# A change to a kernel

A Trainium2 kernel in raw Bass. Each change is traced through the code before it is run; then its result is given, and at the end why.

## The inputs

From the reference program:

~~~python
D_MODEL = 2048
BATCH = 1
SEQ = 256
DEPTH = 2
CHUNK = 64
N_MIXERS = 2
N_A = (DEPTH + 1) // 2
N_B = DEPTH // 2
RMS_EPS = 1e-6
A_HEAD = 64
A_HEADS = D_MODEL // A_HEAD
A_DECAY_LORA = max(32, int(round(1.8 * D_MODEL ** 0.5 / 32)) * 32)
A_AAA_LORA = max(32, int(round(1.8 * D_MODEL ** 0.5 / 32)) * 32)
A_MV_LORA = max(32, int(round(1.3 * D_MODEL ** 0.5 / 32)) * 32)
A_GATE_LORA = max(32, int(round(0.6 * D_MODEL ** 0.8 / 32)) * 32)
A_GN_EPS = A_HEAD * 1e-5
B_HEADS = 16
B_HEAD_DIM = 128
B_KV_RANK = 512
B_IDX_HEADS = 8
B_IDX_DIM = 128
TOPK_MAX = 256
Q_BLOCK = 128
B_Q_W = B_HEADS * B_HEAD_DIM
B_QI_W = B_IDX_HEADS * B_IDX_DIM
B_IN_W = B_Q_W + B_KV_RANK + B_QI_W + B_IDX_DIM + B_IDX_HEADS
B_SCALE = B_HEAD_DIM ** -0.5
B_IDX_W_SCALE = (B_IDX_HEADS ** -0.5) * (B_IDX_DIM ** -0.5)
D_FF = ((8 * D_MODEL // 3 + 255) // 256) * 256
kernel_name = 'hybrid_rwkv7_dsa_adaln_encoder'
~~~

The reference program's inputs, by name, type and shape:

~~~text
x: float32 [1, 256, 2048]
c: float32 [1, 2048]
ada_w: float32 [2, 2048, 12288]
ada_b: float32 [2, 12288]
a_mu: float32 [1, 6, 2048]
a_w_rkv: float32 [1, 3, 2048, 2048]
a_w0: float32 [1, 2048]
a_w1: float32 [1, 2048, 96]
a_w2: float32 [1, 96, 2048]
a_a0: float32 [1, 2048]
a_a1: float32 [1, 2048, 96]
a_a2: float32 [1, 96, 2048]
a_v0: float32 [0, 2048]
a_v1: float32 [0, 2048, 64]
a_v2: float32 [0, 64, 2048]
a_g1: float32 [1, 2048, 256]
a_g2: float32 [1, 256, 2048]
a_k_k: float32 [1, 2048]
a_k_a: float32 [1, 2048]
a_r_k: float32 [1, 32, 64]
a_ln_w: float32 [1, 2048]
a_ln_b: float32 [1, 2048]
a_w_o: float32 [1, 2048, 2048]
b_w_in: float32 [1, 2048, 3720]
b_kv_norm: float32 [1, 512]
b_kidx_norm: float32 [1, 128]
b_w_uk: float32 [1, 16, 128, 512]
b_w_uv: float32 [1, 16, 512, 128]
b_w_o: float32 [1, 2048, 2048]
f_w1: float32 [2, 2048, 5632]
f_w3: float32 [2, 2048, 5632]
f_w2: float32 [2, 5632, 2048]
final_norm: float32 [2048]
~~~

## The kernel

This version passes the check below. Parts that the changes do not touch are left out, as marked.

~~~python
from contextlib import ExitStack
import concourse.bass as bass
from concourse import mybir
P = 128
T = 256
D = 2048
KT = D // P
FF = 5632
FT = FF // P
HD = 64
C = 64
NC = T // C
COLS = 256
UK = 4
UNIT = UK * COLS
RAW, SPL = 8, 4
EARLY = 8
ADA_FIRST = 48
DEC = -0.6065306597126334
NEG = -3.0e38
TAKEN = -3.3e38
BAR = -1.0e30
TOPK = 64
HEADS, KVR, IH = 16, 512, 8
IDX_SCALE = (IH ** -0.5) * (128 ** -0.5)
# ... lines 26 to 31 stand in the diff
ACT = mybir.ActivationFunctionType
AX = mybir.AxisListType.X
MUL, ADD, SUB, MAX = ALU.mult, ALU.add, ALU.subtract, ALU.max
PV_MU, PV_W0, PV_A0, PV_KK, PV_KA, PV_RK, PV_LNW, PV_LNB, PV_FN = 0, 96, 112, 128, 144, 160, 176, 192, 208
PV_ADA, PV_KVN, PV_KIN, PV_N = 224, 416, 420, 421
# ... lines 37 to 42 left out
def chunks(ap):
    return ap.rearrange("p (c t) -> p c t", c=NC)
# ... lines 45 to 65 left out
class Normed:
    def __init__(self, prog, shift, scale):
        self.p, self.shift, self.scale = prog, shift, scale
# ... lines 69 to 86 left out
        at = 16 * self.scale + k
        p.nc.vector.scalar_tensor_tensor(p.nt[:, k % 4, :], p.x[:, k, :], p.mod[:, at:at + 1], p.rstd[:], MUL,
                                         MUL).then_inc(p.s("normed"), 1)
    def high(self, act, k):
        p = self.p
        act.wait_ge(p.s("normed"), self.t0 + k + 1)
        at = 16 * self.shift + k
        p.nc.scalar.activation(p.act_hi[:, k, :], p.nt[:, k % 4, :], ACT.Identity, bias=p.mod[:, at:at + 1]).then_inc(p.s("act_hi"), 1)
    def low(self, dve, k):
        p = self.p
        dve.wait_ge(p.s("act_hi"), self.a0 + k + 1)
        at = 16 * self.shift + k
        p.nc.vector.scalar_tensor_tensor(p.act_lo[:, k, :], p.nt[:, k % 4, :], p.mod[:, at:at + 1],
                                         p.act_hi[:, k, :].bitcast(F32), ADD, SUB).then_inc(p.s("act_ready"), 1)
class Mixed:
# ... lines 102 to 112 left out
    def m1(self, act, k, c):
# ... lines 114 to 116 left out
        p.nc.scalar.activation(p.m1[:, c % 2:c % 2 + 1, :], p.hpad[:, bass.ds(k, 1), 1:T + 1], ACT.Copy,
                               scale=p.omu[:, bass.ds(k + 16 * self.mu, 1)]).then_inc(p.s("mix_m1"), 1)
# ... lines 119 to 135 left out
    def low(self, dve, k, c=None):
# ... lines 137 to 139 left out
        p.nc.vector.tensor_tensor(self.lo[:, bass.ds(k, 1), :], p.mixf[:, c:c + 1, :], self.hi[:, bass.ds(k, 1), :].bitcast(F32),
                                  SUB).then_inc(p.s("act_ready"), 1)
# ... lines 142 to 155 left out
class MixedWhole:
# ... lines 157 to 159 left out
    def act_one(self, act, mu, k, step, c):
        p = self.p
        act.wait_ge(p.s("mixed"), step + (self.m0 - 1))
        p.nc.scalar.activation(p.m1[:, c % 2:c % 2 + 1, :], p.hpad[:, bass.ds(k, 1), 1:T + 1], ACT.Copy,
                               scale=p.omu[:, bass.ds(k + 16 * mu, 1)]).then_inc(p.s("mix_m1"), 1)
# ... lines 165 to 198 left out
class AddGated(Evac):
# ... lines 200 to 229 left out
    def scaled(self, act, m):
        p = self.p
        p.nc.scalar.activation(p.fin[:, bass.ds(m, 1), :], p.x[:, bass.ds(m, 1), :], ACT.Copy,
                               scale=p.pv[:, bass.ds(m + PV_FN, 1)]).then_inc(p.s("out_scaled"), 1)
# ... lines 234 to 272 left out
class Glu(Evac):
# ... lines 274 to 287 left out
    def dve(self, dve, i, g, used):
# ... lines 289 to 292 left out
        else:
# ... lines 294 to 302 left out
            nc.vector.tensor_tensor(p.hid_lo[:, bass.ds(i * 2, 2), :], p.hf[:], p.hid_hi[:, bass.ds(i * 2, 2), :].bitcast(F32),
                                    SUB).then_inc(s("hid_lo"), 1)
# ... lines 305 to 327 left out
class Linear:
# ... lines 329 to 341 left out
        self.stretches, at = [], 0
# ... lines 343 to 424 left out
        at = 1 if self.order or s0 == 0 else 0
# ... lines 426 to 514 left out
    def tensor(self, pe):
# ... lines 516 to 534 left out
        def body(i, starts=False, ends=False):
            for g in range(2):
                pe.wait_ge(s(f"group_taken{g}"), i + (self.c0 + 1))
                for q in range(self.begun if starts and g == 0 else 0, 4):
# ... lines 539 to 544 left out
                    p.multiply(u, kt, kt * q, 4 * kt, COLS, ((0, P), (P, 2 * P)), self.act_src,
                               (2 * g, 2 * g + 1), "tile_done" if ends and u == 7 else None).then_inc(s("unit_used"), 1)
        at = 0
# ... lines 548 to 560 left out
class Loras:
# ... lines 562 to 572 left out
        I = prog.i
# ... lines 574 to 579 left out
    def place(self, n):
        if n < self.taken_first:
            return n % 8
        return (1, 2, 3, 5, 6, 7)[(n - self.taken_first) % 6]
    def user_before(self, n):
        earlier = [m for m in range(n) if self.place(m) == self.place(n)]
# ... lines 586 to 591 left out
    def sync_rest(self, sp, units):
        p, s = self.p, self.p.s
        for u in units:
            sp.wait_ge(s("lora_out"), 1 + max(n for n, (q, t) in enumerate(self.groups) if self.unit(q, t) == u))
            p.load_unit(sp, u, self.following["source"](0, u))
# ... lines 597 to 613 left out
        p, nc, s, ps = self.p, self.p.nc, self.p.s, self.p.ps
# ... lines 615 to 645 left out
    def product(self, pe, n):
        p, nc, s, ps = self.p, self.p.nc, self.p.s, self.p.ps
# ... lines 648 to 655 left out
        for b in range(2):
# ... lines 657 to 660 left out
            else:
                for kk in range(2):
                    last = nc.tensor.matmul(o, p.raw[:, u, kk * 512 + m * P:kk * 512 + (m + 1) * P],
                                            p.lhid[:, 2 + kk, :], start=kk == 0, stop=kk == 1)
        last.then_inc(s("lora_out"), 1)
    def tensor(self, pe):
        p, nc, s, ps = self.p, self.p.nc, self.p.s, self.p.ps
        for n, units, kt, cols, banks, done in self.inner:
            for u in units:
# ... lines 670 to 676 left out
                for b, bank in enumerate(banks):
                    width = min(cols, P)
                    for kk in range(kt):
                        last = nc.tensor.matmul(ps[0:width, bank, 0:T], w[:, kk, b * P:b * P + width], p.lmix[n][:, k0 + kk, :],
                                                start=k0 + kk == 0, stop=k0 + kk == KT - 1)
# ... lines 682 to 684 left out
        for g in range(2):
            pe.wait_ge(s(f"group_taken{g}"), self.c0 + 1)
        for n in range(self.taken_first):
# ... lines 688 to 694 stand in the diff
        prog.mods_made += KT
        prog.pairs += 4
        prog.cgs += 1
# ... lines 698 to 707 left out
        p, s, I = self.p, self.p.s, self.p.i
# ... lines 709 to 733 left out
    def pool(self, pool):
# ... lines 735 to 738 left out
            ins.then_inc(s("made"), 1)
            count[0] += 1
        def wait():
# ... lines 742 to 748 stand in the diff
                                     pattern=[[-1, P]], channel_multiplier=1))
        assert count[0] == self.ident_made
        wait()
        for h in range(2):
            made(nc.gpsimd.memset(p.blk[h * HD:(h + 1) * HD, h * HD:(h + 1) * HD], 1.0))
# ... lines 754 to 762 left out
        select(q["B"][:], p.blk[:], ALU.is_gt, 0, [[1, P]], -1)
        select(q["F"][:], p.blk[:], ALU.is_ge, 0, [[1, P]], -1)
        made(nc.gpsimd.tensor_scalar(q["E"][:], q["F"][:], -1.0, None, MUL))
        wait()
        select(q["A2"][:], p.blk[:], ALU.is_gt, 0, [[-1, P]], 1)
        select(q["A1"][:], q["A2"][:], ALU.is_gt, 0, [[-1, P]], 1)
        within(q["A1"], 32)
        made(nc.gpsimd.tensor_tensor(q["A2"][:], q["A2"][:], q["A1"][:], SUB))
# ... lines 771 to 794 left out
    def m1(self, act, q, k):
# ... lines 796 to 798 left out
        at = 16 * self.inputs[q][0] + k
        p.nc.scalar.activation(p.m1[:, n % 2, :], p.hpad[:, k, 1:T + 1], ACT.Copy, scale=p.omu[:, at:at + 1]).then_inc(p.s("mix_m1"), 1)
# ... lines 801 to 806 left out
        at = PV_MU + 16 * self.inputs[q][0] + k
# ... lines 808 to 813 left out
    def low(self, dve, k):
        p = self.p
        dve.wait_ge(p.s("act_hi"), k + 1)
        p.nc.vector.tensor_tensor(self.inputs[1][1][:, k, 1, :], p.mixf[:, k % 4, :], self.inputs[1][1][:, k, 0, :].bitcast(F32),
                                  SUB).then_inc(p.s("act_ready"), 1)
    def modulated(self, act, k):
# ... lines 820 to 823 left out
        p.nc.scalar.activation(h, h, ACT.Identity, scale=p.mod[:, 16 + k:17 + k], bias=p.mod[:, k:k + 1]).then_inc(p.s("modulated"), 1)
    def scalar(self, act):
# ... lines 826 to 834 left out
        act.wait_ge(s("made"), self.all_made)
# ... lines 836 to 852 left out
    def vector(self, dve):
# ... lines 854 to 858 left out
        def biased(k):
            dve.wait_ge(s("ada_added"), 2 * k + 2)
            both = p.mod[:, 0:2 * KT].rearrange("p (q k) -> p q k", q=2)[:, :, k]
            bias = p.pv[:, PV_ADA:PV_ADA + 2 * KT].rearrange("p (q k) -> p q k", q=2)[:, :, k]
            nc.vector.tensor_tensor(both, both, bias, ADD).then_inc(s("mod_ready"), 1)
# ... lines 864 to 884 left out
        dve.wait_ge(s("made"), self.all_made)
# ... lines 886 to 907 left out
    def tensor(self, pe):
        p, nc, s = self.p, self.p.nc, self.p.s
        src = self.inputs[0][1]
        pe.wait_ge(s("made"), self.ident_made)
# ... lines 912 to 932 left out
class Attention:
# ... lines 934 to 963 left out
    def sync(self, sp):
# ... lines 965 to 969 left out
        def more(n):
# ... lines 971 to 988 left out
    def inverse(self, act, n, side, scale, dst):
        p, nc, s = self.p, self.p.nc, self.p.s
        act.wait_ge(s("isq_summed"), n + 1)
        nc.scalar.activation(dst, p.ps[:, 3, side], ACT.Ln, scale=scale, bias=p.cst[:, 0:1]).then_inc(s("iln"), 1)
        act.wait_ge(s("iln"), n + 1)
        nc.scalar.activation(dst, dst, ACT.Exp, scale=-0.5).then_inc(s("irstd"), 1)
# ... lines 995 to 1001 left out
    def relu(self, act, n):
# ... lines 1003 to 1007 left out
        p.nc.scalar.activation(p.rel[:, n % 4, 0:w], self.score_bank(n), ACT.Relu).then_inc(s("relu"), 1)
    def score_bank(self, n):
        return self.p.ps[:, (4, 5, 6, 3)[n % 4], 0:self.width[self.jobs[n][0]]]
    def exps(self, act, k):
# ... lines 1012 to 1014 left out
        for qt in range(2):
            last = nc.scalar.activation(lgf[:, self.parts[qt]], lgf[:, self.parts[qt]], ACT.Exp, bias=st[:, 2 + qt:3 + qt],
                                        scale=ATT_SCALE, accum_out=st[:, 4 + qt:5 + qt])
        last.then_inc(s("exps"), 1)
    def scalar(self, act):
        p, nc, s, ps = self.p, self.p.nc, self.p.s, self.p.ps
# ... lines 1021 to 1094 left out
    def remainder(self, dve, k):
        p, s = self.p, self.p.s
        dve.wait_ge(s("o_hi"), k + 1)
        p.nc.vector.tensor_tensor(p.hid_lo[:, k:k + 1, :], p.ps[:, 3:4, 0:T],
                                  p.hid_hi[:, k:k + 1, :].bitcast(F32), SUB).then_inc(s("o_lo"), 1)
    def vector(self, dve):
        p, nc, s, ps = self.p, self.p.nc, self.p.s, self.p.ps
# ... lines 1102 to 1127 left out
        for qt in range(2):
            nc.vector.memset(p.sco[0:HD, qt, width[qt] - C:width[qt]], NEG).then_inc(s("limited"), 1)
# ... lines 1130 to 1216 left out
    def tensor(self, pe):
        p, nc, s, ps = self.p, self.p.nc, self.p.s, self.p.ps
# ... lines 1219 to 1235 left out
        nc.tensor.matmul(ps[:, 3, T:2 * T], p.ones[:], p.isq[:, 4, :], start=True, stop=True).then_inc(s("isq_summed"), 1)
# ... lines 1237 to 1292 left out
class Program:
# ... lines 1294 to 1314 left out
    def s(self, name):
        if name not in self.sems:
            self.sems[name] = self.nc.alloc_semaphore(name)
        return self.sems[name]
# ... lines 1319 to 1325 left out
    def layout(self):
        nc = self.nc
        at = [16512]
        def place(name, shape, dt=F32, offset=None):
            size = 4
            for n in shape[1:]:
                size *= n
            if offset is None:
                offset = at[0]
                at[0] += (size + 31) // 32 * 32
            t = nc.alloc_sbuf_tensor_at(name, shape, dt, offset=offset)
            return t, offset
# ... lines 1338 to 1344 stand in the diff
        self.x, _ = place("x", [P, KT, T])
        self.ada_ring, _ = place("ada_ring", [P, 2, D])
        self.aout = nc.alloc_sbuf_tensor_at("aout", [P, KT, T], F32, offset=at[0] - 2 * D * 4)
        self.silu, _ = place("silu", [P, D])
        self.hid, o_hid = place("hid", [P, KT, 2, T], F32R)
        self.hid_hi, self.hid_lo = self.hid[:, :, 0, :], self.hid[:, :, 1, :]
        o_hid2 = o_hid + KT * T * 4
        square = lambda name: place(name, [P, P])[0]
        self.ident, self.ones, self.blk = square("ident"), square("ones"), square("blk")
        head = lambda name: place(name, [P, HD])[0]
        self.ident64, self.minus64, self.m_D = head("ident64"), head("minus64"), head("m_D")
        self.centre64 = head("centre64")
        two = lambda name: place(name, [P, 2, HD])[0]
        self.m_XE, self.m_BF, self.m_A = two("m_XE"), two("m_BF"), two("m_A")
        self.carry, _ = place("carry", [P, T])
        self.pv, _ = place("pv", [P, PV_N])
# ... lines 1361 to 1367 stand in the diff
        assert at[0] <= 229368, at[0]
        v = lambda name, shape, off, dt=F32: place(name, shape, dt, off)[0]
        self.squares_in = v("squares_in", [P, KT, T], o_act)
        self.sigmoids = v("sigmoids", [P, D], o_hid)
        self.first_mix = v("first_mix", [P, KT, T], o_act)
        more = v("first_ring", [P, 2, D], o_split + 4 * SPL * UNIT)
        self.first_ring = [self.ada_ring[:, 0, :], self.ada_ring[:, 1, :], more[:, 0, :], more[:, 1, :]]
        self.square = {n: v(f"square_{n}", [P, P], o_act2 + 512 * k) for k, n in enumerate(("Xd", "D", "A1", "A2", "B", "F", "E"))}
# ... lines 1376 to 1392 left out
        self.R = []
        def rw(name, shape):
            size = 4
            for n in shape[1:]:
                size *= n
            t = v(name, shape, o[0])
            o[0] += size
            return t
        arrived = [rw(f"in{j}", [P, 5, T]) for j in range(2)]
        for j in range(2):
            b = {"in": arrived[j]}
            for n in ("rho_al", "rho_al_kept"):
                b[n] = rw(f"{n}{j}", [P, NC, 2, HD])
            b["bon"] = [rw(f"bon{q}_{j}", [P, T]) for q in range(2)]
            for n in ("XE", "BF"):
                b[n] = rw(f"{n}{j}", [P, NC, 2, HD])
            for n in ("A", "DX2", "DX4", "D8B", "VK"):
                if j == 0 and n == "DX2":
                    self.lhid = v("lhid", [P, 4, T], o[0])
# ... lines 1412 to 1418 stand in the diff
            b["Pi_end"] = rw(f"Pi_end{j}", [P, 8])
            self.R.append(b)
        assert o[0] <= o_u + 28736, (o[0], o_u + 28736)
# ... lines 1422 to 1434 left out
        self.ps = self.ctx.enter_context(nc.psum_tensor("ps", [P, 8, 512], F32))
# ... lines 1436 to 1462 left out
    def split_lo(self, dve, i, u, s0, n):
        dve.wait_ge(self.s("hi_ready"), i * 8 + (s0 + u + 1))
        self.nc.vector.tensor_tensor(self.wlo[:, u % SPL, 0:n], self.raw[:, u, 0:n],
                                     self.whi[:, u % SPL, 0:n].bitcast(F32), SUB).then_inc(self.s("unit_split"), 1)
# ... lines 1467 to 1474 left out
        for kk, pair in parts:
# ... lines 1476 to 1512 left out
        at = slice(16 * piece, 16 * piece + 16)
# ... lines 1514 to 1527 left out
    def rstd_from_sums(self, act, n0):
        nc, s = self.nc, self.s
        act.wait_ge(s("sum_square"), n0 + 1)
        nc.scalar.activation(self.rstd[:], self.ps[:, 6, 0:T], ACT.Ln, scale=1.0 / D, bias=self.cst[:, 0:1]).then_inc(s("ln_ms"), 1)
        act.wait_ge(s("ln_ms"), n0 + 1)
        nc.scalar.activation(self.rstd[:], self.rstd[:], ACT.Exp, scale=-0.5).then_inc(s("rstd"), 1)
    def together(self, *phases):
        with self.nc.Block(no_gpsimd_drain=not any(p.has_pool for p in phases)) as block:
            @block.sync
            def _(sp):
# ... lines 1538 to 1540 left out
            def _(act):
# ... lines 1542 to 1544 left out
            def _(dve):
# ... lines 1546 to 1548 left out
            def _(pe):
                for p in phases:
                    p.tensor(pe)
            if any(p.has_pool for p in phases):
                @block.gpsimd
                def _(pool):
# ... lines 1555 to 1557 left out
    def rwkv(self, loras):
        nc, s, ps, R = self.nc, self.mixing_sem, self.ps, self.R
        H = (slice(0, HD), slice(HD, P))
        LEFT, RIGHT = slice(0, T), slice(T, 2 * T)
# ... lines 1562 to 1565 left out
        def bank(j, b, side=LEFT):
            return ps[:, 4 * j + b, side]
# ... lines 1568 to 1577 left out
        L = KT // 2
# ... lines 1579 to 1584 left out
        def at(eng, i, name, j):
            wait(eng, name, i * 2 + (j + 1 + one(name)))
        def past(eng, i, name):
            wait(eng, name, i * 2 + one(name))
        def past2(eng, i, name):
            wait(eng, name, i * 2 + (one(name) - 2))
        def place(n):
            return self.ada_ring[:, n // 2 % 2, (n % 2) * W:(n % 2 + 1) * W]
# ... lines 1593 to 1596 left out
        def sync(sp):
# ... lines 1598 to 1608 left out
            def tiles(i):
                for j in range(2):
                    for n in ("bon", "vb", "kka"):
# ... lines 1612 to 1614 left out
            def gates(i):
                for j in range(2):
                    past(sp, i, "yg")
                    sp.dma_start(R[j]["g"][:], self.scr[5, bass.ds(i * 2 + j, 1)].rearrange("m p t -> p (m t)")).then_inc(s(f"g_loaded{j}"), 16)
            def body(i, more):
                ada(i, 6, 7)
                ada(i + 1, 0, 1, 2, 3)
                if more:
# ... lines 1623 to 1625 left out
            loras.projections_stored(sp)
            for j in range(2):
                projected(0, j)
            loras.first_stored(sp)
            for j in range(2):
                low_rank(0, j)
            loras.all_stored(sp)
            ada(0, 0, 1, 2, 3)
# ... lines 1634 to 1643 stand in the diff
            def copy(name, dst, src, scale=1.0):
                nc.scalar.activation(dst, src, ACT.Copy, scale=scale).then_inc(s(name), 1)
            def col(i, first, j):
                return self.pv[:, bass.ds(i * 2 + (first + j), 1)]
            def prep_v(i):
                for j in range(2):
                    b = R[j]
                    act.wait_ge(s(f"in_loaded{j}"), i * 32 + 32)
                    past(act, i, "ka")
                    nc.scalar.activation(b["q1"][:], b["in"][:, 1, :], ACT.Copy, scale=col(i, PV_KK, j)).then_inc(s("q1"), 1)
                for j in range(2):
                    at(act, i, "q1", j)
                    nc.scalar.activation(R[j]["kk"][:], R[j]["q1"][:], ACT.Square).then_inc(s("sq"), 1)
            def prep_values(i):
                for j in range(2):
                    past(act, i, "VK")
                    copy("vb", R[j]["vb"][:], R[j]["in"][:, 2, :])
            def prep_exp(i):
                for j in range(2):
# ... lines 1663 to 1676 stand in the diff
            def take_y(i):
                for j in range(2):
                    at(act, i, "Yp", j)
                    past(act, i, "yg")
                    b = R[j]
                    if j == 0:
                        nc.scalar.activation(b["yc"][:], bank(j, 0), ACT.Copy).then_inc(s("y0"), 1)
                    else:
                        nc.scalar.activation(b["yc"][H[1]], bank(j, 0)[H[0]], ACT.Copy)
                        nc.scalar.activation(b["yc"][H[0]], bank(j, 0)[H[1]], ACT.Copy).then_inc(s("y0"), 1)
            def centred_square(i):
                for j in range(2):
                    at(act, i, "y0", j)
                    nc.scalar.activation(R[j]["yr"][:], R[j]["yc"][:], ACT.Square).then_inc(s("ycsq"), 1)
            def log_variance(i):
                for j in range(2):
                    at(act, i, "varp", j)
                    nc.scalar.activation(R[j]["yr"][:], bank(j, 0), ACT.Ln, scale=1.0 / HD, bias=self.cst[:, 1:2]).then_inc(s("lnv"), 1)
            def inverse_root(i):
                for j in range(2):
                    at(act, i, "lnv", j)
                    nc.scalar.activation(R[j]["yr"][:], R[j]["yr"][:], ACT.Exp, scale=-0.5).then_inc(s("rsv"), 1)
            def rounded(i):
                for j in range(2):
                    at(act, i, "yg", j)
                    nc.scalar.activation(self.hid_hi[:, bass.ds(i * 2 + j, 1), :], R[j]["yo"][:].unsqueeze(1), ACT.Copy).then_inc(s("y_hi"), 1)
            def keep(i):
                for j in range(2):
                    at(act, i, "al", j)
                    past(act, i, "Yp")
                    b = R[j]
                    if j == 0:
                        copy("kept", b["rho_al_kept"][:, 1:NC], b["rho_al"][:, 1:NC])
                    else:
                        nc.scalar.activation(b["rho_al_kept"][H[1], 1:NC], b["rho_al"][H[0], 1:NC], ACT.Copy)
                        copy("kept", b["rho_al_kept"][H[0], 1:NC], b["rho_al"][H[1], 1:NC])
# ... lines 1713 to 1716 left out
            def stage_M(i, post):
                if post:
                    take_y(i - 1)
# ... lines 1720 to 1726 stand in the diff
                        nc.scalar.activation(b["Pi_end"][H[1], 0:NC], ends[H[0]], ACT.Copy)
                        copy("Pi_end", b["Pi_end"][H[0], 0:NC], ends[H[1]])
            def stage_N(i, post, prep):
                if prep:
                    prep_v(i + 1)
                evac(i, "DX2", "DX2", 2)
                if post:
                    centred_square(i - 1)
                evac(i, "VK", "VK", 3)
                if prep:
                    prep_values(i + 1)
                else:
                    self.split_hi(act, 0, 0, s0, p0, UNIT)
                    self.split_hi(act, 0, 1, s0, p0, UNIT)
                evac(i, "DX4", "DX4", 2)
                keep(i)
                if post:
                    log_variance(i - 1)
                evac(i, "D8B", "D8B", 2)
                if post:
                    inverse_root(i - 1)
                if prep:
                    prep_exp(i + 1)
# ... lines 1750 to 1755 stand in the diff
                    for j in range(2):
                        act.wait_ge(s("Rp"), i * 8 + (2 * c + j + 1))
                        copy("R", R[j]["Rr"][:], bank(j, 2, slice(c * HD, (c + 1) * HD)))
                    if prep and c == 0:
                        prep_norm(i + 1)
                    if c < NC - 1:
                        for j in range(2):
                            act.wait_ge(s("Sp"), i * 6 + (2 * c + j + 1))
                            nc.scalar.activation(R[j]["S"][:], bank(j, 1, slice(c * HD, (c + 1) * HD)), ACT.Copy,
                                                 scale=R[j]["Pi_end"][:, c:c + 1]).then_inc(s("S"), 1)
                    elif post:
                        rounded(i - 1)
            nc.scalar.preload_act_table_set("natural_log_exp_and_others")
            gate = loras.taken_first
            loras.take(act, gate)
            prep_v(0)
            loras.take(act, gate + 1)
            prep_values(0)
            loras.take(act, gate + 2)
# ... lines 1775 to 1780 stand in the diff
            stage_M(0, False)
            stage_N(0, False, True)
            stage_C(0, False, True)
            stage_M(1, True)
            for i in range(1, L - 2, 2):
                stage_N(i, True, True)
                stage_C(i, True, True)
                stage_M(i + 1, True)
                stage_N(i + 1, True, True)
                stage_C(i + 1, True, True)
                stage_M(i + 2, True)
            stage_N(L - 1, True, False)
            stage_C(L - 1, True, False)
            take_y(L - 1)
            centred_square(L - 1)
            log_variance(L - 1)
            inverse_root(L - 1)
            rounded(L - 1)
        def vector(dve):
            def tt(name, out, a, b, op):
                nc.vector.tensor_tensor(out, a, b, op).then_inc(s(name), 1)
            def col(i, first, j):
                return self.pv[:, bass.ds(i * 2 + (first + j), 1)]
            def prep_a(i):
                for j in range(2):
                    b = R[j]
                    dve.wait_ge(s(f"in_loaded{j}"), i * 32 + 32)
                    past(dve, i, "Pn")
                    nc.vector.tensor_tensor_scan(b["Ls"][:], self.carry[:], b["in"][:, 3, :], 0.0, MUL, ADD).then_inc(s("Ls"), 1)
# ... lines 1810 to 1817 stand in the diff
                at(dve, i, "k2", j)
                nc.vector.scalar_tensor_tensor(b["rb"][:], r, col(i, PV_RK, j), b["k2"][:], MUL, MUL).then_inc(s("rb"), 1)
# ... lines 1820 to 1834 stand in the diff
                b = R[j]
                at(dve, i, "rkn", j)
# ... lines 1837 to 1843 stand in the diff
                for j in range(2):
                    b = R[j]
                    at(dve, i, "M1p", j)
                    tt("XE", b["XE"][:], pairs_of(j, 1), bc_pairs(self.m_XE), MUL)
                    at(dve, i, "M3p", j)
                    tt("Dd", b["Dd"][:], heads4(bank(j, 3)), bc(self.m_D), MUL)
                for j in range(2):
                    b = R[j]
                    at(dve, i, "XE", j)
                    tt("P1", b["W"][:], bc(self.ident64), b["XE"][:, :, 0], SUB)
                if late:
                    remainder(i - 2)
            def rest_of_M3(i):
                for j in range(2):
                    tt("A", R[j]["A"][:], heads4(bank(j, 3)).unsqueeze(1).to_broadcast([P, 2, NC, HD]),
                       self.m_A[:].unsqueeze(2).to_broadcast([P, 2, NC, HD]), MUL)
            def keys(i):
                for j in range(2):
                    at(dve, i, "M2p", j)
                    tt("BF", R[j]["BF"][:], pairs_of(j, 1), bc_pairs(self.m_BF), MUL)
# ... lines 1864 to 1868 left out
            def gated_in(i, q):
                for j in range(2):
# ... lines 1871 to 1873 left out
                    nc.vector.scalar_tensor_tensor(b["y"][:], b["y"][:], col(i, PV_LNW, j), b["bon"][q][:], MUL, ADD).then_inc(s("yb"), 1)
            def gated(i):
                for j in range(2):
# ... lines 1877 to 1879 left out
                    nc.vector.scalar_tensor_tensor(b["yo"][:], b["y"][:], col(i, PV_LNB, j), b["g"][:], ADD, MUL).then_inc(s("yg"), 1)
# ... lines 1881 to 1900 left out
            def stage_N(i, q, post, prep):
                rest_of_M3(i)
                if prep:
                    prep_a(i + 1)
                adas(i, 2)
                keys(i)
                if prep:
                    for j in range(2):
                        prep_b(i + 1, j)
                adas(i, 3)
                grow(i, "P2", 1, ADD, "P1")
                adas(i, 4)
                grow(i, "P3", 1, ADD, "P2")
                grow(i, "P4", 3, ADD, "P3")
                if post:
                    normed(i - 1)
                    gated_in(i - 1, 1 - q)
                adas(i, 5, 6)
                grow(i, "W32", 1, SUB, "P4")
                if prep:
                    prep_c(i + 1, 1 - q)
                adas(i, 7)
                grow(i, "W64", 3, SUB, "W32")
            def stage_C(i, post, prep):
                for c in range(NC):
                    for j in range(2):
                        dve.wait_ge(s("Up"), i * 8 + (2 * c + j + 1))
                        nc.vector.tensor_copy(R[j]["Uu"][:], bank(j, 3, slice(c * HD, (c + 1) * HD))).then_inc(s("U"), 1)
                    if c == 0:
                        if prep:
                            for j in range(2):
                                prep_d(i + 1, j)
                        ada_sums(i)
                    if c in (1, 2) and prep:
                        prep_e(i + 1, c - 1)
                    if prep and c % 2:
                        adas(i + 1, c // 2)
                    if c == 2 and post:
# ... lines 1939 to 1944 stand in the diff
                prep_d(0, j)
                prep_e(0, j)
            stage_M(0, False)
            adas(0, 0, 1)
            stage_N(0, 0, False, True)
            stage_C(0, False, True)
            stage_M(1, False)
            for i in range(1, L - 2, 2):
                stage_N(i, 1, True, True)
                stage_C(i, True, True)
                stage_M(i + 1)
                stage_N(i + 1, 0, True, True)
                stage_C(i + 1, True, True)
                stage_M(i + 2)
            stage_N(L - 1, 1, True, False)
            stage_C(L - 1, True, False)
            remainder(L - 2)
            dve.wait_ge(s("ada_half"), L * HALVES)
            dve.sem_inc(s("ada_added"), L * TILES)
            for u in range(2):
                dve.sem_inc(s(f"ada_loaded{u}"), 8 * L * TILES)
            at(dve, L - 1, "Yp", 0)
            for u in range(2):
                self.split_lo(dve, 0, u, s0, UNIT)
            normed(L - 1)
            gated_in(L - 1, 1)
            gated(L - 1)
            remainder(L - 1)
            self.split_lo(dve, 0, 2, s0, UNIT)
        def tensor(pe):
            def go():
                pe.sem_inc(s("go"), 1)
            def both(o, lhsT, rhs, start=True, stop=True, turned=0):
# ... lines 1978 to 1983 stand in the diff
                    last = both(o[:, c * HD:(c + 1) * HD], lhsT[:, c], rhs[:, c])
                return last
            def turn4(j, b, side, src, ident):
                o = bank(j, b, side)
                for c in range(NC):
                    last = both(o[:, c * HD:(c + 1) * HD], src[:, c], ident)
                return last
            def beside4(b, side, lhsT, rhs, name=None):
                for c in range(NC):
                    for j in range(2):
# ... lines 1994 to 2007 stand in the diff
                        last = both(ps[:, 4 * j + b, c * P:(c + 1) * P], lhsT(j)[:, c], R[j]["rho_al"][:, c].rearrange("p q n -> p (q n)"), turned=j)
                        if c == NC - 1:
# ... lines 2010 to 2027 stand in the diff
                    mm4(j, 2, LEFT, b["XE"][:, :, 0], b["Dd"])
                    mm4(j, 2, RIGHT, b["Dd"], b["XE"][:, :, 0]).then_inc(s("DX2p"), 1)
                pairs(1, lambda j: chunks(R[j]["ka"][:]), "M2p")
                needs(1, "A", "vb")
                beside4(3, LEFT, lambda j: chunks(R[j]["vb"][:]), lambda j, c: self.centre64)
                beside4(3, RIGHT, lambda j: chunks(R[j]["ka"][:]), lambda j, c: self.ident64, "VKp")
                for j in range(2):
                    D2, X2 = R[j]["DX2"][:, 0], R[j]["DX2"][:, 1]
# ... lines 2036 to 2043 stand in the diff
                needs(1, "DX4")
                beside4(2, RIGHT, lambda j: chunks(R[j]["be"][:]), lambda j, c: self.minus64, "be_turned")
                for j in range(2):
                    if j:
                        at(pe, i, "be_turned", j)
                        go()
                    mm4(j, 2, LEFT, R[j]["DX4"][:, 1], R[j]["DX4"][:, 0]).then_inc(s("D8Bp"), 1)
                for j in range(2):
                    needs(j, "P2")
                    mm4(j, 1, LEFT, R[j]["DX4"][:, 0], R[j]["W"]).then_inc(s("P3p"), 1)
                for j in range(2):
# ... lines 2055 to 2067 stand in the diff
                for j in range(2):
                    needs(j, "W32")
                    turn4(j, 2, LEFT, R[j]["W"], self.ident64)
                    mm4(j, 2, RIGHT, R[j]["A"][:, 1], R[j]["W"]).then_inc(s("TZ32p"), 1)
                for j in range(2):
                    b = R[j]
# ... lines 2074 to 2080 stand in the diff
                        b = R[j]
                        o = bank(j, 2, col)
                        both(o, b["BF"][:, c, 0], b["VK"][:, 0, c], start=True, stop=False)
                        if c == 1:
                            at(pe, i, "kept", j)
                        pe.wait_ge(s("S"), i * 6 + (2 * (c - 1) + j + 1))
                        go()
                        both(o, b["rho_al_kept"][:, c, 0], b["S"][:], start=False, stop=True).then_inc(s("Rp"), 1)
                    for j in range(2):
                        b = R[j]
                        o = bank(j, 0, col)
# ... lines 2092 to 2098 stand in the diff
                        if c:
                            both(o, b["S"][:], b["rho_al_kept"][:, c, 1], start=False, stop=False)
                        else:
                            at(pe, i, "W64", j)
                        pe.wait_ge(s("R"), i * 8 + (2 * c + j + 1))
                        go()
                        both(bank(j, 3, col), b["W"][:, c], b["Rr"][:], start=True, stop=True).then_inc(s("Up"), 1)
                    for j in range(2):
                        b = R[j]
                        if c < NC - 1:
                            o = bank(j, 1, col)
                            both(o, b["VK"][:, 1, c], b["VK"][:, 0, c], start=True, stop=False)
                            if c:
                                both(o, self.ident64, b["S"][:], start=False, stop=False)
                            pe.wait_ge(s("U"), i * 8 + (2 * c + j + 1))
                            go()
                            both(o, b["D8B"][:, 1, c], b["Uu"][:], start=False, stop=True).then_inc(s("Sp"), 1)
                        else:
                            pe.wait_ge(s("U"), i * 8 + (2 * c + j + 1))
                            go()
                        last = both(bank(j, 0, col), b["Uu"][:], b["XE"][:, c, 1], start=False, stop=True)
                        if c == NC - 1:
                            last.then_inc(s("Yp"), 1)
            gate = loras.taken_first
            for n in range(4):
# ... lines 2124 to 2143 stand in the diff
            pe.wait_ge(self.s("group_taken0"), c0 + 1)
            for u in range(3):
                pe.wait_ge(self.s("unit_split"), s0 + u + 1)
                pe.wait_ge(s("y_lo"), UK * (u + 1))
                self.multiply(u, UK, UK * u, KT, COLS, ((0, P), (P, 2 * P)), self.hid, (0, 1)).then_inc(self.s("unit_used"), 1)
        return Stage(sync, scalar, vector, tensor)
    def ffn(self, layer, pieces, following):
        I = self.i
# ... lines 2152 to 2162 left out
        for n, (phase, pairs, kt) in enumerate(phases):
# ... lines 2164 to 2178 left out
    def build(self):
        I = self.i
# ... lines 2181 to 2189 left out
        phases, before = [entry], entry
# ... lines 2191 to 2195 left out
        loras = Loras(self, w_o)
# ... lines 2197 to 2254 left out
~~~

## The check

Each version is built for the chip and then run in the instruction-level simulator with its race detector on. The run must end, and the outputs must be finite and agree with the reference within bounds. A version can fail by a data race, a semaphore race, a deadlock, NaN or inf, wrong values, a read of memory that it has not written, or a refusal by the build. The simulator fills memory that was never written with NaN and refuses most reads of bytes that still belong to an earlier tile.

## Change 1, to the kernel above

~~~diff
--- before.py
+++ after.py
@@ -26,6 +26,7 @@
 ATT_SCALE = 128 ** -0.5
 RMS_EPS = 1e-6
 GN_EPS = HD * 1e-5
+NORM_EPS = 1e-24
 F32 = mybir.dt.float32
 F32R = mybir.dt.float32r
 ALU = mybir.AluOpType
@@ -688,7 +689,7 @@
             self.product(pe, n)
 class Entry:
     has_pool = True
-    ident_made, all_made = 8, 37
+    ident_made, all_made = 10, 39
     def __init__(self, prog, weights, following, inputs):
         self.p, self.weights, self.following, self.inputs = prog, weights, following, inputs
         prog.norms += 1
@@ -742,7 +743,7 @@
             pool.wait_ge(s("made"), count[0])
         for t, v in ((p.ident, 0.0), (p.ones, 1.0), (p.blk, 0.0)):
             made(nc.gpsimd.memset(t[:], v))
-        for n, v in enumerate((RMS_EPS, GN_EPS, 8 * 0.6931471805599453, 0.0)):
+        for n, v in enumerate((RMS_EPS, GN_EPS, 8 * 0.6931471805599453, 0.0, -NORM_EPS, 65536.0 * NORM_EPS)):
             made(nc.gpsimd.memset(p.cst[:, n:n + 1], v))
         wait()
         made(nc.gpsimd.affine_select(out=p.ident[:], in_=p.ident[:], compare_op=ALU.not_equal, fill=1.0, base=0,
@@ -1338,7 +1339,9 @@
         self.raw, o_raw = place("raw", [P, RAW, UNIT])
         self.whi, o_split = place("whi", [P, SPL, UNIT], F32R)
         self.wlo, _ = place("wlo", [P, SPL, UNIT], F32R)
+        at[0] += 64
         self.act, o_act = place("act", [P, KT, 2, T], F32R)
+        at[0] += 64
         self.act_hi, self.act_lo = self.act[:, :, 0, :], self.act[:, :, 1, :]
         o_act2 = o_act + KT * T * 4
         self.U, o_u = place("U", [P, 7184])
@@ -1361,7 +1364,7 @@
         self.omu, _ = place("omu", [P, 96])
         self.omka, _ = place("omka", [P, 16])
         self.mod, _ = place("mod", [P, 192])
-        self.cst, _ = place("cst", [P, 4])
+        self.cst, _ = place("cst", [P, 8])
         self.parts, _ = place("parts", [P, 8])
         self.rstd, _ = place("rstd", [P, T])
         self.tmp, _ = place("tmp", [P, 2, T])
@@ -1412,7 +1415,9 @@
                 b[n] = rw(f"{n}{j}", [P, 2, NC, HD])
             for n in ("Dd", "W"):
                 b[n] = rw(f"{n}{j}", [P, NC, HD])
-            for n in ("be", "ka", "vb", "g", "Ls", "Pi", "Pn", "Px", "q1", "rk", "kk", "k2", "rb", "y", "yc", "yr", "yo"):
+            b["Pi"] = rw(f"Pi{j}", [P, NC, C + 1])
+            o[0] += 16
+            for n in ("be", "ka", "vb", "g", "Ls", "Pn", "q1", "rk", "kk", "k2", "rb", "y", "yc", "yr", "yo"):
                 b[n] = rw(f"{n}{j}", [P, T])
             for n in ("Rr", "Uu", "S"):
                 b[n] = rw(f"{n}{j}", [P, HD])
@@ -1634,10 +1639,11 @@
             tiles(1)
             loras.gates_stored(sp)
             ada(0, 4, 5)
-            loras.sync_rest(sp, range(8))
             with sp.Fori(0, L - 2) as i:
                 body(i, True)
+            loras.sync_rest(sp, range(4))
             body(L - 2, False)
+            loras.sync_rest(sp, range(4, 8))
             ada(L - 1, 6, 7)
             gates(L - 1)
         def scalar(act):
@@ -1663,14 +1669,17 @@
                     b = R[j]
                     at(act, i, "Ls", j)
                     past(act, i, "Pi_end")
-                    nc.scalar.activation(b["Pi"][:], b["Ls"][:], ACT.Exp, scale=DEC).then_inc(s("Pi"), 1)
+                    nc.scalar.activation(b["Pi"][:, :, 1:], chunks(b["Ls"][:]), ACT.Exp, scale=DEC).then_inc(s("Pi"), 1)
                     nc.scalar.activation(b["Pn"][:], b["Ls"][:], ACT.Exp, scale=-DEC).then_inc(s("Pn"), 1)
-                    at(act, i, "Lx", j)
-                    nc.scalar.activation(b["Px"][:], b["Px"][:], ACT.Exp, scale=DEC).then_inc(s("Px"), 1)
+            def prep_sums(i):
+                for j in range(2):
+                    at(act, i, "rbs", j)
+                    past(act, i, "kkn")
+                    nc.scalar.activation(R[j]["rk"][:], bank(j, 0), ACT.Relu, bias=self.cst[:, 4:5]).then_inc(s("ssc"), 1)
             def prep_norm(i):
                 for j in range(2):
                     at(act, i, "ssc", j)
-                    nc.scalar.activation(R[j]["rk"][:], R[j]["rk"][:], ACT.Ln, scale=65536.0).then_inc(s("lnk"), 1)
+                    nc.scalar.activation(R[j]["rk"][:], R[j]["rk"][:], ACT.Ln, scale=65536.0, bias=self.cst[:, 5:6]).then_inc(s("lnk"), 1)
                 for j in range(2):
                     at(act, i, "lnk", j)
                     nc.scalar.activation(R[j]["rk"][:], R[j]["rk"][:], ACT.Exp, scale=-0.5, bias=self.cst[:, 2:3]).then_inc(s("rkn"), 1)
@@ -1720,7 +1729,7 @@
                 for j in range(2):
                     at(act, i, "M1p", j)
                     b = R[j]
-                    ends = chunks(b["Pi"][:])[:, :, C - 1]
+                    ends = b["Pi"][:, :, C]
                     if j == 0:
                         copy("Pi_end", b["Pi_end"][:, 0:NC], ends)
                     else:
@@ -1750,6 +1759,8 @@
                 else:
                     self.split_hi(act, 0, 2, s0, p0, UNIT)
                 evac(i, "TZ16", "DX2", 2)
+                if prep:
+                    prep_sums(i + 1)
                 evac(i, "TZ32", "DX4", 2)
             def stage_C(i, post, prep):
                 for c in range(NC):
@@ -1775,6 +1786,7 @@
             prep_exp(0)
             loras.take(act, gate + 3)
             loras.take(act, gate + 4)
+            prep_sums(0)
             prep_norm(0)
             for n in range(5, 8):
                 loras.take(act, gate + n)
@@ -1810,8 +1822,6 @@
             def prep_b(i, j):
                 b = R[j]
                 r, k, v, sw, a = (b["in"][:, n, :] for n in range(5))
-                at(dve, i, "Ls", j)
-                tt("Lx", b["Px"][:], b["Ls"][:], sw, SUB)
                 nc.vector.tensor_scalar(b["k2"][:], a, col(i, PV_KA, j), self.omka[:, bass.ds(i * 2 + j, 1)], MUL, ADD).then_inc(s("t1"), 1)
                 at(dve, i, "t1", j)
                 tt("k2", b["k2"][:], b["k2"][:], k, MUL)
@@ -1820,15 +1830,14 @@
             def prep_c(i, q):
                 for j in range(2):
                     at(dve, i, "rbs", j)
-                    nc.vector.tensor_scalar(R[j]["rk"][:], bank(j, 0), 1e-24, None, MAX).then_inc(s("ssc"), 1)
                     past2(dve, i, "yb")
                     tt("bon", R[j]["bon"][q][:], bank(j, 0, RIGHT), R[j]["in"][:, 2, :], MUL)
             def prep_d(i, j):
                 b = R[j]
-                at(dve, i, "Px", j)
+                at(dve, i, "Pn", j)
                 past(dve, i, "M2p")
                 past(dve, i, "kept")
-                tt("rho", b["rho_al"][:, :, 1], chunks(b["in"][:, 0, :]), chunks(b["Pi"][:]), MUL)
+                tt("rho", b["rho_al"][:, :, 1], chunks(b["in"][:, 0, :]), b["Pi"][:, :, 1:], MUL)
                 past(dve, i, "D8Bp")
                 tt("ka", b["ka"][:], b["k2"][:], b["Pn"][:], MUL)
             def prep_e(i, j):
@@ -1837,7 +1846,7 @@
                 tt("kkn", b["kk"][:], b["q1"][:], b["rk"][:], MUL)
                 at(dve, i, "kkn", j)
                 tt("kka", b["q1"][:], b["kk"][:], b["in"][:, 4, :], MUL)
-                tt("al", b["rho_al"][:, :, 0], chunks(b["kk"][:]), chunks(b["Px"][:]), MUL)
+                tt("al", b["rho_al"][:, :, 0], chunks(b["kk"][:]), b["Pi"][:, :, 0:C], MUL)
                 at(dve, i, "kka", j)
                 tt("be", b["be"][:], b["q1"][:], b["Pn"][:], MUL)
             def stage_M(i, late=True):
@@ -1939,6 +1948,9 @@
                         gated(i - 1)
             prep_a(0)
             for j in range(2):
+                nc.vector.memset(R[j]["Pi"][:, :, 0:1], 1.0).then_inc(s("Pi_first"), 1)
+            dve.wait_ge(s("Pi_first"), 2)
+            for j in range(2):
                 prep_b(0, j)
             prep_c(0, 0)
             for j in range(2):
@@ -1978,6 +1990,7 @@
                 for h in range(2):
                     last = nc.tensor.matmul(o[H[h ^ turned]], lhsT[H[h]], rhs[H[h]], start=start, stop=stop, skip_group_check=True)
                 return last
+            ones64 = self.ones[:, 0:HD]
             def mm4(j, b, side, lhsT, rhs):
                 o = bank(j, b, side)
                 for c in range(NC):
@@ -1994,14 +2007,13 @@
                         last = both(bank(j, b, side)[:, c * HD:(c + 1) * HD], lhsT(j)[:, c], rhs(j, c), turned=j)
                         if name and c == NC - 1:
                             last.then_inc(s(name), 1)
-            def prep(i, post, j):
+            def prep(i, j):
                 b = R[j]
-                if post:
-                    at(pe, i - 2, "lnv", j)
                 at(pe, i, "sq", j)
-                nc.tensor.matmul(bank(j, 0), self.blk[:], b["kk"][:], start=True, stop=True)
                 at(pe, i, "rb", j)
-                nc.tensor.matmul(bank(j, 0, RIGHT), self.blk[:], b["rb"][:], start=True, stop=True).then_inc(s("rbs"), 1)
+                go()
+                both(bank(j, 0), ones64, b["kk"])
+                both(bank(j, 0, RIGHT), ones64, b["rb"]).then_inc(s("rbs"), 1)
             def pairs(b, lhsT, name):
                 for c in range(NC):
                     for j in range(2):
@@ -2010,18 +2022,22 @@
                             last.then_inc(s(name), 1)
             def var(i, j):
                 at(pe, i, "ycsq", j)
-                nc.tensor.matmul(bank(j, 0), self.blk[:], R[j]["yr"][:], start=True, stop=True).then_inc(s("varp"), 1)
+                go()
+                both(bank(j, 0), ones64, R[j]["yr"]).then_inc(s("varp"), 1)
             def stage_M(i):
                 at(pe, i, "be", 1)
                 go()
                 be = lambda j: chunks(R[j]["be"][:])
                 pairs(1, be, "M1p")
                 beside4(3, LEFT, lambda j: R[j]["rho_al"][:, :, 0], lambda j, c: be(j)[:, c], "M3p")
-            def stage_N(i, post, more):
+            def needs_of(i):
                 def needs(j, *names):
                     for n in names:
                         at(pe, i, n, j)
                     go()
+                return needs
+            def stage_N(i):
+                needs = needs_of(i)
                 for j in range(2):
                     b = R[j]
                     needs(j, "XE", "Dd")
@@ -2036,8 +2052,8 @@
                     needs(j, "DX2")
                     mm4(j, 2, LEFT, X2, D2)
                     mm4(j, 2, RIGHT, D2, X2).then_inc(s("DX4p"), 1)
-                for j in range(2) if post else ():
-                    var(i - 1, j)
+            def stage_W(i, more):
+                needs = needs_of(i)
                 for j in range(2):
                     needs(j, "P1", "BF")
                     mm4(j, 1, LEFT, R[j]["DX2"][:, 0], R[j]["W"]).then_inc(s("P2p"), 1)
@@ -2055,13 +2071,13 @@
                     needs(j, "D8B", "VK", "P3")
                     mm4(j, 3, LEFT, R[j]["D8B"][:, 0], R[j]["W"]).then_inc(s("P4p"), 1)
                 if more:
-                    prep(i + 1, post, 0)
+                    prep(i + 1, 0)
                 for j in range(2):
                     needs(j, "P4")
                     turn4(j, 2, LEFT, R[j]["W"], self.ident64)
                     mm4(j, 2, RIGHT, R[j]["A"][:, 0], R[j]["W"]).then_inc(s("TZ16p"), 1)
                 if more:
-                    prep(i + 1, post, 1)
+                    prep(i + 1, 1)
                 for j in range(2):
                     needs(j, "TZ16")
                     mm4(j, 1, LEFT, R[j]["DX2"][:, 0], R[j]["DX2"][:, 1]).then_inc(s("W32p"), 1)
@@ -2074,7 +2090,7 @@
                     needs(j, "TZ32")
                     mm4(j, 3, LEFT, b["DX4"][:, 0], b["DX4"][:, 1]).then_inc(s("W64p"), 1)
                     both(bank(j, 2, slice(0, HD)), b["BF"][:, 0, 0], b["VK"][:, 0, 0]).then_inc(s("Rp"), 1)
-            def stage_C(i, post, more):
+            def stage_C(i, more):
                 for c in range(NC):
                     col = slice(c * HD, (c + 1) * HD)
                     for j in range(2) if c else ():
@@ -2092,7 +2108,8 @@
                         if c == 0:
                             if more:
                                 at(pe, i + 1, "bon", j)
-                            elif post:
+                                at(pe, i + 1, "ssc", j)
+                            else:
                                 at(pe, i - 1, "lnv", j)
                             go()
                         both(o, b["VK"][:, 0, c], b["BF"][:, c, 1], start=True, stop=False)
@@ -2124,20 +2141,21 @@
                 loras.product(pe, gate + n)
             pe.wait_ge(s("lora_taken"), 3 + gate)
             for j in range(2):
-                prep(0, False, j)
+                prep(0, j)
             for n in range(4, 8):
                 loras.product(pe, gate + n)
             pe.wait_ge(s("lora_taken"), loras.groups_taken)
             stage_M(0)
-            stage_N(0, False, True)
-            stage_C(0, False, True)
-            stage_M(1)
-            with nc.Fori(1, L - 1, engines=[pe.engine], hint_back_edge=True, head_slot={pe.engine: 0}) as i:
-                stage_N(i, True, True)
-                stage_C(i, True, True)
+            stage_N(0)
+            with nc.Fori(0, L - 1, engines=[pe.engine], hint_back_edge=True, head_slot={pe.engine: 0}) as i:
+                stage_W(i, True)
+                stage_C(i, True)
                 stage_M(i + 1)
-            stage_N(L - 1, True, False)
-            stage_C(L - 1, True, False)
+                stage_N(i + 1)
+                for j in range(2):
+                    var(i, j)
+            stage_W(L - 1, False)
+            stage_C(L - 1, False)
             for j in range(2):
                 var(L - 1, j)
             at(pe, L - 1, "lnv", 0)
~~~

### Trace

1. The hunks in order.
   - `NORM_EPS` is added. `ident_made`/`all_made` rise by 2. Two more `cst` memsets fill columns 4 and 5.
   - Layout: 64 bytes on each side of `act`; `cst` becomes `[P, 8]`. `Pi` becomes `[P, NC, C + 1]` plus 16 bytes; `Px` goes.
   - `sync_rest(range(8))` before the sp loop is split into 0..3 after the loop and 4..7 after `body(L - 2, False)`.
   - ACT: `Pi` goes to columns 1..64; `Px` goes; new `prep_sums` (bank 4j, `rk`, semaphore `ssc`); a bias in the Ln; `ends` is column 64; calls in `stage_N` and start-up.
   - DVE: `Lx` and `ssc` go; `rho` and `al` read slices of `Pi`; `prep_d` waits `Pn`; a memset of column 0 with `Pi_first`.
   - PE: `prep` and `var` use 64×64 ones through `both`; the `lnv` wait in `prep` goes; `stage_N` splits into N and W; `stage_C` waits `ssc`; the loop runs 0..L-2.

2. Pool counts. Before: 3 + 4 memsets and one affine_select make 8. Now 3 + 6 + 1 = 10, so `assert count[0] == self.ident_made` holds. `all_made` rises by the same two. Columns 4 and 5 are written by `memset(p.cst[:, n:n + 1], v)` before the entry's `all_made` waits.

3. SBUF in bytes: 16512 + raw 32768 + whi/wlo 32768 + act 32768 + U 28736 + x 16384 + ada_ring 16384 + silu 8192 + hid 32768 = 217280. Squares 1536, heads 1024, pairs 1536, carry 1024, pv 1696, omu 384, omka 64, mod 768, cst 32, parts 32, rstd 1024 and tmp 2048 bring 228448. `cst` already took 32 after rounding. Adding 128 gives 228576, under 229368.

4. The rw area: two 1024-byte arrays become 1040 + 16 bytes, so each j shrinks by 992 and the end assertion gets easier. Offsets stay multiples of 32. `lhid` and everything up to `W0` keep their places. Views in the left-out layout lines cannot be compared with the shifted arrays; nothing printed makes a new overlap.

5. Values of `Pi`. Does `Pi[:, :, 0:C]` replace exp(DEC·(Ls − sw))? Within a chunk Ls[t] − sw[t] = Ls[t−1], provided `carry` restarts each chunk, which the old per-chunk form also needed. At t = 0 the value is exp(0) = 1, the memset column. `ends` at column C is the old `C - 1`. Shapes are [P,4,64] on both sides.

6. Who writes `Pi` before `al`? Column 0 is written by the DVE memset, then `dve.wait_ge(s("Pi_first"), 2)`. Later trips write only `1:`, so it persists. Columns 1..64 come from ACT just before `Pn`; `prep_d` waits `Pn` of the same j. ScalarE is strict FIFO per the Trainium skill's TensorE page, and the later increment stands for the earlier instruction, as the one increment on `take_y`'s second j = 1 copy also requires. `al` follows `rho` on DVE.

7. Overwriting `Pi`: ACT's next exp waits `Ls`(i). DVE issues `al`(i−1) in stage_C(i−2) and the scan for i in stage_N(i−1), so `Ls` follows the reads in the DVE queue. `Pi_end` covers the ACT read. The scan's overwrite of `Ls` waits `past(dve, i, "Pn")`, after both remaining readers.

8. Removed names: printed waits on `Lx` and `Px` all vanish with their increments. `prep_b` lost its `Ls` wait, but no longer reads `Ls`. The left-out sp waits cannot be seen.

9. Norm arithmetic: Relu(s − 1e-24), then Ln(65536·rk + 65536e-24), is Ln(65536·max(s, 1e-24)). That is the old clamp. `rk` is overwritten only after `past(act, i, "kkn")`, the previous DVE read.

10. New matmuls: `both(bank(j, 0), ones64, b["kk"])` gives [64,64] by [64,256] into 64 partitions per half. Stationary, moving and output start at 0 or 64. Each half sums its own 64 rows, as `blk` did. `ones` was filled with 1.0 in the entry and the attention still uses it. With `turned=0` row half h always writes output half h, and stage_C writes bank 4j the same way, so different row tiles do not share a quadrant. LEFT and RIGHT are each closed by their own `start`/`stop`, so clearing bits harms no open sum.

11. The removed `lnv` wait: can `prep(i+1)` overwrite bank 4j while ACT still reads the variance of i−1? PE reaches it after `needs(j, "D8B", "VK", "P3")` for j = 0 and 1. In ACT's `stage_N`, `log_variance(i - 1)` for both j precedes `evac(i, "D8B", ...)`. The D8B increments therefore follow both reads in ACT's FIFO. For i = 0 there is no earlier variance. Closed.

12. The PE order: M(0), N(0); then for i = 0..6 W(i), C(i), M(i+1), N(i+1), var(i); then W(7), C(7), var(7). The old order put var(i−1) after DX4 of stage_N(i), which is the same place. First trip: W(0), prep(1). Middle, i = 3: prep(4), C(3), var(3). Last, i = 6: prep(7), var(6). All loop indices are i or i+1. The epilogue's `at(pe, i - 1, "lnv", j)` uses 6.

13. Deadlock: ACT `prep_sums(i+1)` stands between TZ16 and TZ32. PE issues prep(i+1,0) before TZ16 and prep(i+1,1) before W32, both before needing TZ32. Their `sq` and `rb` come from earlier ACT and DVE work. `stage_C` c = 0 waits `ssc`, issued before TZ32 on ACT. No cycle. At start-up prep(0) precedes products 4..7, and ACT takes gate+4 before `prep_sums(0)`; `rbs`(0) is already on its way.

14. Delayed loads: units 0..3 are issued before `body(L - 2, False)`; ACT's `split_hi` in stage_N(L−1) needs units 0..2. Each load still waits `lora_out`, so `raw` is free of lora readers. Units 4..7 follow inside the same stage.

15. PSUM bank 4j: ACT now reads LEFT (`ssc`) and DVE reads RIGHT (`bon`) after the same `rbs`, with no mutual wait. The Trainium skill's PSUM page warns that even reads by two engines collide in one bank × quadrant. Nothing printed orders them. In the steady state DVE reaches `bon` only after `grow(i, "W32", ...)`, behind TZ16 and the W32 matmuls, whereas ACT may start at TZ16. At start-up ACT has two `take` calls first. They tend to be apart, without a guarantee. The bytes are disjoint and both are reads, so no data can change in the memory model; a check that flags read against read by bank would report it.

16. Later writes to that bank are safe: stage_C waits both `bon` and `ssc` before the first Y matmul, and var waits `ycsq`, after ACT has taken Y.

17. Weighing: counts, space, the shifted `Pi`, the loop rotation and the dropped `lnv` wait all close. The remaining exposure is the unordered ACT and DVE reads of bank 4j, with hidden layout views second. The riskiest new access is prep's overwrite of the variance bank, closed by `needs(j, "D8B", "VK", "P3")`. The forecast is a pass, with a bank conflict as the main alternative.

Verdict before the run: it passes the check (chance of passing: 67 in 100).

### Result

The version failed with a data race.

~~~text
PsumBankConflict: PSUM bank conflict (core 0): Activation READ(ps) and the earlier DVE READ(ps) both use PSUM bank 0, partitions 0-31, and nothing orders them: the earlier instruction is DVE instruction #295 and engine Activation is only synchronized with DVE instructions through #294.
Prior Instruction I-3395 : DVE TensorTensor wait:S[rbs]>=1 out=[dt.float32@bon0_0_111_set:[[256, 128], [1, 256]]] in=[dt.float32@ps_set+256:[[4096, 128], [1, 256]], dt.float32@in0_107_set+512:[[1280, 128], [1, 256]]] op=AluOpType.mult  update:S[bon]++1
Current Instruction I-1611 : ACT Activation wait:S[rbs]>=1 out=[dt.float32@rk0_131_set:[[256, 128], [1, 256]]] in=[dt.float32@ps_set:[[4096, 128], [1, 256]], dt.float32@cst_74_set+4:[[8, 128], [1, 1]], 1, 0] func=ActivationFunctionType.Relu  update:S[ssc]++1
~~~

## Trying a fix

Step 15 of the trace found this. Bank 0 is `bank(0, 0)`: ACT's Relu in `prep_sums` and DVE #295, the `bon` multiply in `prep_c`, each wait only `rbs`>=1, while Activation is synchronized with DVE only through #294. Bank 4 has the same gap. A repair can order the two reads; waiting `ssc` in `prep_c` restores the old order, sums before `bon`.

~~~diff
--- before.py
+++ after.py
@@ -1830,5 +1830,5 @@
             def prep_c(i, q):
                 for j in range(2):
-                    at(dve, i, "rbs", j)
+                    at(dve, i, "ssc", j)
                     past2(dve, i, "yb")
                     tt("bon", R[j]["bon"][q][:], bank(j, 0, RIGHT), R[j]["in"][:, 2, :], MUL)
~~~

Each Relu waits `rbs` and raises `ssc`, so `bon` now follows both the sums and ACT's read, for either j. ACT issues `prep_sums(i + 1)` after TZ16 and before TZ32; DVE reaches `prep_c` after W32, which needs only TZ16, so no cycle forms. At start-up ACT's `take` calls need no `bon`. No count or size changes. The remaining risk is a second fault in left-out lines, such as an overlapping view. Chance of passing: 85 in 100.

The patched version passed the check.

The run confirms that `bon` after `ssc` orders the two reads for both j and the check found no second fault; the patched version was not run on a chip. The patch cures the fault and gives up the overlap of `bon` with the Relu. "which needs only TZ16" is false: PE's queue puts `prep(i + 1, 1)`, with its `sq` and `rb` waits, before W32. Those increments come from `prep_v` and `prep_b`, earlier in the ACT and DVE queues than `prep_sums` and `prep_c`, so still no cycle forms. That ACT's `take` calls need no `bon` rests on left-out lines; the run ended without a deadlock. The `ssc` wait in `stage_C` now repeats what `bon` implies.

## Why change 1 failed

The rule is per bank and quadrant, not per byte: the message says so, and so does the Trainium skill's PSUM page. Before the change DVE issued both reads of bank 4j in `prep_c`, the `ssc` clamp and then `bon`, so one engine's queue kept them apart.

A chip would be harmed where the reads overlap: the PSUM page measures ScalarE-read against VectorE-read, disjoint columns included, raising `PSUM_COLLISION` with mostly wrong data in colliding readers. This kernel on a chip is not run.

The trace in hindsight. Step 15 found the exact pair, said "Nothing printed orders them", cited the page's warning, and then discounted it. Two assumptions carried the discount. The first was that reads arriving at likely different times are safe: "They tend to be apart, without a guarantee". A check for missing order does not ask how far apart they fall. The second was "The bytes are disjoint and both are reads, so no data can change in the memory model". The PSUM page says the opposite for a chip: colliding reads return wrong data, at disjoint columns too.

The check runs with its race detector on, and the result counts this bank conflict as a data race. Step 15 was therefore already a finding, and step 17 should have forecast a data race instead of ranking the bank conflict as the alternative to a pass. Step 16 is sound but covers only the later writes to the bank; it does not order the two reads. The byte sums in steps 3 and 4 recount correctly. The patched version adds only the missing wait, and its pass agrees with the deadlock argument of step 13 and with step 11 on the dropped `lnv` wait.

To carry over. When a change moves one of two PSUM accesses to another engine, check that waits order the two within each bank and quadrant, even when both only read and their columns are disjoint. A shared wait on the producing matmul gives no such order.
